# A change to a kernel

A Trainium2 kernel in Tile for eight cores. Each change is traced through the code before it is run; then its result is given, and at the end why.

## The inputs

From the reference program:

~~~python
D_MODEL = 2048
BATCH = 1
SEQ = 256
DEPTH = 1
HEAD_DIM = 128
A_Q_HEADS = 8
A_KV_HEADS = 2
A_WINDOW = 128
A_BLOCK = 128
B_HEADS = 8
GRID_W = 64
B_WIN_R = 8
B_WIN_C = 16
B_QBLK_R = 8
B_QBLK_C = 16
D_FF = 5632
MACARON_W = 0.5
RMS_EPS = 1e-6
NEG_INF = -1e30
A_Q_W = A_Q_HEADS * HEAD_DIM
A_KV_W = A_KV_HEADS * HEAD_DIM
B_W = B_HEADS * HEAD_DIM
IN_PROJ_W = A_Q_W + 2 * A_KV_W + 3 * B_W + 2 * D_MODEL
kernel_name = "hybrid_window_gqa_natten2d_macaron"
_drawn_inputs = setup_float32
def setup_float32(seed: int = 0) -> dict:
    key = jax.random.key(0)
    ks = jax.random.split(key, 20)
    f32 = jnp.float32
    def w(k, shape, fan_in):
        return jax.random.normal(k, shape, f32) * (fan_in ** -0.5)
    def gain(k):
        return 1.0 + 0.05 * jax.random.normal(k, (DEPTH, D_MODEL), f32)
    return {
        "x": jax.random.normal(ks[0], (BATCH, SEQ, D_MODEL), f32),
        "ffn1_pre_g": gain(ks[1]),
        "ffn1_w_in": w(ks[2], (DEPTH, D_MODEL, 2 * D_FF), D_MODEL),
        "ffn1_w_out": w(ks[3], (DEPTH, D_FF, D_MODEL), D_FF),
        "ffn1_post_g": gain(ks[4]),
        "mix_pre_g": gain(ks[5]),
        "w_in": w(ks[6], (DEPTH, D_MODEL, IN_PROJ_W), D_MODEL),
        "b_gate": 0.01 * jax.random.normal(ks[7], (DEPTH, 2 * D_MODEL), f32),
        "sink_a": jax.random.normal(ks[8], (DEPTH, A_Q_HEADS), f32),
        "rpb_b": 0.02 * jax.random.normal(ks[9], (DEPTH, B_HEADS, 2 * B_WIN_R - 1, 2 * B_WIN_C - 1), f32),
        "w_up_a": w(ks[10], (DEPTH, A_Q_W, D_MODEL), A_Q_W),
        "w_up_b": w(ks[11], (DEPTH, B_W, D_MODEL), B_W),
        "w_out": w(ks[12], (DEPTH, D_MODEL, D_MODEL), D_MODEL),
        "mix_post_g": gain(ks[13]),
        "ffn2_pre_g": gain(ks[14]),
        "ffn2_w_in": w(ks[15], (DEPTH, D_MODEL, 2 * D_FF), D_MODEL),
        "ffn2_w_out": w(ks[16], (DEPTH, D_FF, D_MODEL), D_FF),
        "ffn2_post_g": gain(ks[17]),
    }
def setup_float32(seed=0):
    import zlib
    import numpy as np
    out = dict(_drawn_inputs(seed))
    spreads = {}
    factors = {'b_gate': 8.0, 'rpb_b': 6.602, 'ffn2_post_g': 3.582}
    for name, (base, spread) in spreads.items():
        noise = np.random.default_rng([zlib.crc32(name.encode()), seed]).standard_normal(out[name].shape)
        drawn = base * np.exp(spread * noise) if base else spread * noise
        out[name] = __import__('jax').numpy.asarray(drawn.astype(out[name].dtype))
    for name, factor in factors.items():
        out[name] = (out[name] * factor).astype(out[name].dtype)
    return out
def setup_inputs():
    return {k: jnp.asarray(v).astype(jnp.bfloat16) for k, v in setup_float32(0).items()}
~~~

## The kernel

This version passes the check below.

~~~python
import numpy as np
import ml_dtypes
import concourse.bass as bass
from concourse import mybir
BF = mybir.dt.bfloat16
F32 = mybir.dt.float32
ACT = mybir.ActivationFunctionType
ALU = mybir.AluOpType
AX = mybir.AxisListType
NCORE = 8
D = 2048
KC = 16
FSH = 704
EPS = 1e-6
NEG = -1e30
SCALE = 128 ** -0.5
SYNC = mybir.DependencyInfo(mybir.DependencyClass.Sync, mybir.DependencyReason.DATA)
def input_shard_spec():
    c8 = ("core_a", "core_b", "hbm")
    return {
        "ffn1_w_out": (None, c8, None),
        "ffn2_w_out": (None, None, c8),
        "w_out": (None, c8, None),
        "w_up_a": (None, None, c8),
        "w_up_b": (None, None, c8),
    }
def _tables():
    p = np.arange(128)
    ident = np.eye(128, dtype=np.float32)
    anti = ident[::-1].copy()
    sel = (p[:, None] % 16 == np.arange(16)[None, :]).astype(np.float32)
    ones = np.full((128, 128), 1.0 / D, np.float32)
    const = np.concatenate([ident, anti, sel, ones], axis=1)
    q = np.arange(256)
    qc = q % 64
    cs = np.clip(qc - 8, 0, 48)
    valid = (qc[None, :] >= cs[:, None]) & (qc[None, :] < cs[:, None] + 16)
    mb = np.where(valid, 0.0, NEG).astype(np.float32)
    d = np.abs(q[:, None] - q[None, :]).astype(np.float32)
    def rev(m):
        return np.stack([m[0:128][::-1], m[128:256][::-1]], axis=1)
    per = []
    for c in range(8):
        tabs = []
        for s in range(2):
            if c < 4:
                h = 2 * c + s
                tabs.append(rev(np.where(d <= 128, -(2.0 ** -(h + 1)) * d, NEG)))
            else:
                tabs.append(rev(mb))
        tab = np.stack(tabs, axis=1).reshape(128, 1024)
        oh = (p[:, None] == 16 * c + np.arange(16)[None, :]).astype(np.float32)
        fl = np.zeros((128, 4), np.float32)
        fl[:, 0] = 1.0 if c >= 4 else 0.0
        fl[:, 1] = 1.0 if c < 4 else 0.0
        fl[:, 2] = 0.0 if c < 4 else NEG
        per.append(np.concatenate([tab, oh, fl], axis=1))
    per = np.concatenate(per, axis=0)
    return const.astype(ml_dtypes.bfloat16), per.astype(ml_dtypes.bfloat16)
def kernel(tc, ins, outs):
    with tc.sbuf_pool(name="wp", bufs=1) as wp, tc.sbuf_pool(name="ap", bufs=1) as ap, \
            tc.psum_pool(name="ps", bufs=8) as pp:
        with tc.manual_schedule():
            _body(tc, ins, outs, wp, ap, pp)
def _body(tc, ins, outs, wp, ap, pp):
    nc = tc.nc
    out = outs[0]
    const_np, per_np = _tables()
    const_d = nc.inline_tensor(const_np, name="const_tab")
    per_d = nc.inline_tensor(per_np, name="core_tab")
    rpb_pad = nc.dram_tensor("rpb_pad", [14, 128], BF)
    mm = nc.tensor.matmul
    V, S = nc.vector, nc.scalar
    def bank(dt=F32):
        return pp.tile([128, 512 if dt == F32 else 1024], dt, name="bank", tag="bank")
    def st(shape, dt, name, tag=None):
        return ap.tile(shape, dt, name=name, tag=tag or name)
    x0 = st([128, 2, 512], BF, "x0")
    nc.sync.dma_start(out=x0[:], in_=ins["x"][0].rearrange("(t p) d -> p t d", p=128)[:, :, 0:512])
    pid = nc.sync.partition_id()
    gpid = nc.gpsimd.partition_id()
    xr = st([32, D], BF, "xr", "part0")
    for t in range(2):
        nc.gpsimd.dma_start(out=xr[t * 16:(t + 1) * 16, :], in_=ins["x"][0, t * 128:(t + 1) * 128, :][bass.ds(gpid * 16, 16), :])
    rs_recv = [st([128, 4, 512], BF, f"rs{h}") for h in range(2)]
    u2t = [st([128, 8, KC, 16], BF, f"u2_{h}") for h in range(2)]
    r2b = [st([128, 8, 16], F32, f"r2b_{h}") for h in range(2)]
    r3b = [st([128, 8, 16], F32, f"r3b_{h}") for h in range(2)]
    att = [st([128, 8, 256], BF, f"att{i}") for i in range(2)]
    u3 = [a[:].rearrange("p r (c t) -> p r c t", c=KC) for a in att]
    u2 = [u[:] for u in u2t]
    fins = [u[:].rearrange("p r c t -> p r (c t)") for u in u2t]
    hnat = [r[:].rearrange("p a b -> p (a b)") for r in rs_recv]
    r0s = st([128, 8, 32], F32, "r0s")
    sqr = [st([128, 8, 2], F32, f"sqr{h}") for h in range(2)]
    wqkv = wp.tile([128, 3, KC, 256], BF, name="wqkv")
    wflat = wqkv[:].rearrange("p a c f -> p (a c f)")
    hall = wflat[:, 0:10240].rearrange("p (h r k t) -> p h r k t", h=2, r=8, k=5)
    hall5 = wflat[:, 10240:11264].rearrange("p (h a t) -> p h a t", h=2, a=4)
    shared = [t[:] for t in (*rs_recv, *u2t, *r2b, *r3b, *att, *sqr, r0s, wqkv)]
    coll = tc.collective(replica_groups=[list(range(NCORE))], shared_outs=shared, sems=60)
    with coll as cc:
        sem_iter = iter(cc.sems)
        def xfer(out_ap, in_ap, **kw):
            s = next(sem_iter)
            inc = cc.remote_dma_broadcast_einops(out_ap, in_ap, remote_sem=s, **kw)
            cc.wait_inc(s, inc, acquire=[out_ap])
        wlog = []
        def wdma(out_, in_, depth=4, after=None):
            d = nc.sync.dma_start(out=out_, in_=in_)
            if len(wlog) >= depth:
                tc.add_manual_dep(d.ins, wlog[-depth].ins.name, SYNC, reason="depth")
            if after is not None:
                tc.add_manual_dep(d.ins, after.ins.name, SYNC, reason="after")
            wlog.append(d)
        def win_loader(w):
            v = ins[w][0].rearrange("(c p) (two f) -> p c two f", p=128, two=2)
            tiles = []
            def load(c, **kw):
                t = wp.tile([128, 2 * FSH], BF, name=f"win{c}", tag=f"win{c}")
                tiles.append(t)
                wdma(t[:].rearrange("p (a f) -> p a f", a=2), v[:, c, :, bass.ds(pid * FSH, FSH)], **kw)
            return tiles, load
        wo5 = wp.tile([128, D], BF, name="wo5")
        wo = [wp.tile([128, 5, 512], BF, name=f"wo{j}") for j in range(4)]
        w1, load1 = win_loader("ffn1_w_in")
        for c in range(KC):
            load1(c, depth=3 if c < 8 else 4)
        w = ins["ffn1_w_out"]
        wdma(wo5[64:128, :], w[0, 0:64, :])
        for j in range(4):
            wdma(wo[j][:], w[0, 64:704, j * 512:(j + 1) * 512].rearrange("(k p) f -> p k f", p=128))
        wm = ins["w_in"][0].rearrange("(c p) f -> p c f", p=128)
        b4 = pid // 4
        rel = b4 * (pid % 4)
        wg = wp.tile([128, 2, KC, 256], BF, name="wg")
        wup = wp.tile([128, 2, 8, 256], BF, name="wup")
        wout = wp.tile([128, 2, D], BF, name="wout")
        def col_loads(tile, i, off):
            return [(tile[:, i, hh * 4:(hh + 1) * 4, :], wm[:, hh * 4:(hh + 1) * 4, bass.ds(off, 256)]) for hh in range(4)]
        l_qkv, l_g, l_u = [], [], []
        for i, off in enumerate([pid * 256 + b4 * 512, b4 * 1536 + rel * 256 + 1024, b4 * 2304 + rel * 256 + 1280]):
            l_qkv.append(col_loads(wqkv, i, off))
        l_qkv = [l[hh] for hh in range(4) for l in l_qkv]
        for i, off in enumerate([4608, 6656]):
            l_g += col_loads(wg, i, pid * 256 + off)
        for i, n in enumerate(["w_up_a", "w_up_b"]):
            for hh in range(2):
                l_u.append((wup[:, i, hh * 4:(hh + 1) * 4, :], ins[n][0].rearrange("(h p) f -> p h f", p=128)[:, hh * 4:(hh + 1) * 4, :]))
        for i in range(2):
            for hh in range(2):
                l_u.append((wout[:, i, hh * 1024:(hh + 1) * 1024], ins["w_out"][0, i * 128:(i + 1) * 128, hh * 1024:(hh + 1) * 1024]))
        def issue(loads, n, after=None, depth=4):
            for i in range(n):
                wdma(*loads.pop(0), after=after if i == 0 else None, depth=depth)
        issue(l_qkv, 5)
        w2, load2 = win_loader("ffn2_w_in")
        cst = st([128, 400], BF, "cst")
        S.dma_start(out=cst[:, 0:128], in_=const_d[:, 0:128])
        ident, anti, sel, onesd = cst[:, 0:128], cst[:, 128:256], cst[:, 256:272], cst[:, 272:400]
        g0 = st([16, 128], BF, "g0")
        S.dma_start(out=g0[:], in_=ins["ffn1_pre_g"][0, :].rearrange("(c p) -> c p", p=128))
        S.dma_start(out=cst[:, 128:400], in_=const_d[:, 128:400])
        per = st([128, 20], BF, "per")
        tab = st([128, 1024], BF, "tab")
        onehot = per[:, 0:16]
        wtile = st([128, 512], BF, "wtile", "P0")
        V.memset(wtile[:], 0.0)
        onesf = st([128, 128], F32, "onesf")
        V.memset(onesf[:], 1.0)
        epst = st([128, 1], F32, "epst")
        V.memset(epst[:], EPS)
        meanf = st([128, 1], F32, "meanf")
        nc.gpsimd.memset(meanf[:], 1.0 / D)
        mhalf = st([128, 2], F32, "mhalf")
        V.memset(mhalf[:], -0.5)
        dum = st([128, 1], F32, "dum")
        V.memset(dum[:], 1.0)
        def table(func):
            S.activation(dum[:], dum[:], func)
        gpb = st([128, 256], BF, "gpb")
        rpb = st([128, 2, 6, 64], BF, "rpb")
        biasb = st([128, 2, 2, 256], BF, "biasb")
        l_b = [(tab[:], per_d[bass.ds(pid * 128, 128), 0:1024])]
        for s in range(2):
            for a in range(2):
                l_b.append((rpb[a * 64:(a + 1) * 64, s, :, :], bass.AP(rpb_pad, (7 * s + a) * 128, [[1, 64], [128, 6], [1, 64]])))
        l_b.append((gpb[:], ins["ffn2_post_g"][0, bass.ds(pid * 256, 256)].partition_broadcast(128)))
        wb = bank()
        for n in [512] * 7 + [256]:
            mm(wb[:, 0:n], lhsT=wtile[:, 0:128], rhs=wtile[:, 0:n], start=True, stop=True)
        gps0 = bank(BF)
        nc.tensor.transpose(gps0[:, 0:16], g0[:], ident[0:16, 0:16])
        gt0 = st([128, 16], F32, "gt0")
        V.tensor_copy(gt0[:], gps0[:, 0:16])
        u1t = st([128, 4, 2, 128], BF, "u1", "part1")
        u1r = [u2t[i][:].rearrange("p r c t -> p (r c t)")[:, 0:1536].rearrange("p (r c t) -> p r c t", r=8, c=6) for i in range(2)]
        u1 = [u1t[:, c].rearrange("p h n -> p (h n)") for c in range(4)]
        u1 += [u1r[(c - 4) // 6][:, :, (c - 4) % 6, :].rearrange("p r (h u) -> p h r u", h=2) for c in range(4, KC)]
        residT = st([128, 2, KC, 16], F32, "residT")
        resid = [residT[:, t] for t in range(2)]
        for k2 in range(2):
            tp = bank(BF)
            for k in range(2):
                for t in range(2):
                    nc.tensor.transpose(tp[:, k * 256 + t * 128: k * 256 + (t + 1) * 128],
                                        x0[:, t, (2 * k2 + k) * 128:(2 * k2 + k + 1) * 128], ident)
            for k in range(2):
                c = k2 * 2 + k
                src = tp[:, k * 256:(k + 1) * 256]
                if k == 0:
                    V.tensor_scalar(u1[c], src, gt0[:, c:c + 1], None, ALU.mult)
                else:
                    S.activation(u1[c], src, ACT.Copy, scale=gt0[:, c:c + 1])
        def own_rows():
            tp = bank(BF)
            for c in range(KC):
                nc.tensor.transpose(tp[:, c * 32:(c + 1) * 32], xr[:, c * 128:(c + 1) * 128], ident[0:32, 0:32])
            t3 = tp[:, 0:512].rearrange("p (c t) -> p c t", c=KC)
            for i in range(2):
                cs = slice(4 + 6 * i, 10 + 6 * i)
                xa = st([128, 6, 32], BF, f"xa{i}", f"us{i}")
                V.tensor_tensor(xa[:], t3[:, cs, :], gt0[:, cs].unsqueeze(2).to_broadcast([128, 6, 32]), ALU.mult)
                xfer(u1r[i], xa[:], repeat="R p c t -> S p R c t")
            V.tensor_copy(residT[:], t3.rearrange("p c (h u) -> p h c u", h=2))
            sq0 = st([128, KC, 32], F32, "sq0", "ss_")
            S.activation(sq0[:], t3, ACT.Square)
            sr0 = st([128, 32], F32, "sr0")
            V.tensor_reduce(sr0[:], sq0[:].rearrange("p c t -> p t c"), AX.X, ALU.add)
            return sr0
        def own_norm(sr0):
            b = bank()
            mm(b[:, 0:32], lhsT=onesf[:], rhs=sr0[:], start=True, stop=True)
            rt0 = st([128, 32], F32, "rt0")
            S.activation(rt0[:], b[:, 0:32], ACT.Sqrt, bias=epst[:], scale=1.0 / D)
            table(ACT.Silu)
            V.reciprocal(rt0[:], rt0[:])
            xfer(r0s[:], rt0[:], repeat="R p t -> S p R t")
        prs = [bank() for _ in range(5)]
        def in1(c, i):
            for a in range(2):
                o = i * 128 if a == 0 else 768 + i * 128
                mm(prs[i][:, a * 256:(a + 1) * 256], lhsT=w1[c][:, o:o + 128], rhs=u1[c],
                   start=(c == 0 and a == 0), stop=(c == KC - 1), skip_group_check=True)
        K1 = 13
        for c in range(K1):
            if c == 1:
                sr0 = own_rows()
            if c == 4:
                own_norm(sr0)
                nc.gpsimd.memset(wo5[0:64, :], 0.0)
                gn = st([128, 128], BF, "gn")
                V.memset(gn[:], 0.0)
                for i, g in enumerate(["ffn1_post_g", "mix_pre_g", "mix_post_g", "ffn2_pre_g", "ffn2_post_g"]):
                    nc.gpsimd.dma_start(out=gn[i * 16:(i + 1) * 16, :], in_=ins[g][0, :].rearrange("(c p) -> c p", p=128))
                bg = ins["b_gate"][0, :].rearrange("(a f) -> a f", a=2)
                for a in range(2):
                    nc.gpsimd.dma_start(out=gn[80 + 2 * a:82 + 2 * a, :],
                                        in_=bg[a, bass.ds(gpid * 256, 256)].rearrange("(c p) -> c p", p=128))
                g4 = gpid % 4
                nc.gpsimd.dma_start(out=per[:], in_=per_d[bass.ds(gpid * 128, 128), 1024:1044])
                sink0 = st([128, 2], BF, "sink0")
                nc.gpsimd.dma_start(out=sink0[:], in_=ins["sink_a"][0, bass.ds(g4 * 2, 2)].partition_broadcast(128))
                pad = st([14, 128], BF, "pad")
                V.memset(pad[:], 0.0)
                for s in range(2):
                    nc.gpsimd.dma_start(out=pad[7 * s:7 * s + 7, 48:79],
                                        in_=ins["rpb_b"][0, bass.ds(g4 * 2 + s, 1), 4:11, :].rearrange("a r c -> (a r) c"))
                nc.gpsimd.dma_start(out=rpb_pad[:, :], in_=pad[:])
            for i in range(5):
                in1(c, i)
        r0b = st([128, 256], F32, "r0b")
        V.tensor_copy(r0b[:].rearrange("p (h r u) -> p h r u", h=2, r=8), r0s[:].rearrange("p r (h u) -> p h r u", h=2))
        rsz = [st([128, 16], F32, f"rsz{i}") for i in range(2)]
        for i in range(2):
            nc.gpsimd.memset(rsz[i][:], 0.0)
        gps = bank(BF)
        nc.tensor.transpose(gps[:, 0:128], gn[:], ident)
        gt = st([128, 84], F32, "gt")
        V.tensor_copy(gt[:], gps[:, 0:84])
        def gain(i):
            return gt[:, i * 16:(i + 1) * 16]
        def ex(g):
            return g.unsqueeze(2).to_broadcast([128, 16, 16])
        gh = st([128, 3, 16], F32, "gh")
        gg = st([128, 2, 16], F32, "gg")
        for i, (post, wgt) in enumerate([(0, 0.5), (2, 1.0), (4, 0.5)]):
            V.tensor_scalar(gh[:, i, :], gain(post), wgt, None, ALU.mult)
        for i, pre in enumerate([1, 3]):
            V.tensor_tensor(gg[:, i, :], gh[:, i, :], gain(pre), ALU.mult)
        hb = st([128, 4], F32, "hb")
        V.tensor_scalar(hb[:], gt[:, 80:84], 0.5, None, ALU.mult)
        t1 = st([128, 11, 256], BF, "t1", "tt")
        s1 = st([128, 6, 256], BF, "s1", "ss_")
        hh = st([128, 6, 256], BF, "hh")
        V.memset(hh[0:64, 0, :], 0.0)
        def glu1(i):
            V.tensor_tensor(t1[:, 1 + 2 * i:3 + 2 * i, :], prs[i][:].rearrange("p (a n) -> p a n", a=2),
                            r0b[:].unsqueeze(1).to_broadcast([128, 2, 256]), ALU.mult)
            S.activation(s1[64:128, i, :], t1[0:64, 1 + 2 * i, :], ACT.Silu)
            S.activation(s1[0:64, i + 1, :], t1[64:128, 1 + 2 * i, :], ACT.Silu)
        def mul1(i):
            V.tensor_tensor(hh[:, i, :], s1[:, i, :], t1[:, 2 * i, :], ALU.mult)
        for i in range(5):
            for c in range(K1, KC):
                in1(c, i)
            glu1(i)
            if i == 0:
                mx = bank()
                for c in range(KC):
                    mm(mx[:, 0:256], lhsT=w1[c][:, 640:768], rhs=u1[c], start=(c == 0), stop=(c == KC - 1))
                V.tensor_tensor(t1[:, 0, :], mx[:, 0:256], r0b[:], ALU.mult)
                S.activation(s1[64:128, 5, :], t1[0:64, 0, :], ACT.Silu)
                V.tensor_tensor(hh[64:128, 0, :], s1[64:128, 0, :], t1[64:128, 0, :], ALU.mult)
            elif i > 1:
                mul1(i - 1)
        mul1(4)
        mul1(5)
        table(ACT.Sqrt)
        xg = [st([128, KC, 16], F32, f"xg{t}") for t in range(2)]
        def out_mms(half, j):
            b = bank()
            sl = slice(half * 128, (half + 1) * 128)
            def f(k):
                w = wo5[:, j * 512:(j + 1) * 512] if k == 0 else wo[j][:, k - 1, :]
                return lambda: mm(b[:], lhsT=hh[:, k, sl], rhs=w, start=(k == 0), stop=(k == 5))
            return b, [f(k) for k in range(6)]
        marks = {}
        def evac_send(b, part, half, j, scale=None):
            if j % 2 == 1:
                e = S.activation(part[:, j, :], b[:], ACT.Copy, **({} if scale is None else {"scale": scale}))
            elif scale is None:
                e = V.tensor_copy(part[:, j, :], b[:])
            else:
                e = V.tensor_scalar(part[:, j, :], b[:], scale, None, ALU.mult)
            marks["part", half] = e
            xfer(rs_recv[half][:, j, :], part[:, j, :], rearrange="R (S p) f -> S (R p) f")
        def rs_norm(half, stage, nxt):
            rv = rs_recv[half]
            b = bank()
            for c in range(KC):
                mm(b[:, c * 16:(c + 1) * 16], lhsT=rv[:, c // 4, (c % 4) * 128:(c % 4 + 1) * 128], rhs=sel, start=True, stop=True)
            F3 = b[:, 0:256].rearrange("p (c t) -> p c t", c=16)
            sq = st([128, 256], BF, "sq", f"sq{half}")
            S.activation(sq[:], b[:, 0:256], ACT.Square)
            fh = st([128, 16, 16], F32, "fh", f"fh{half}")
            fg = st([128, 16, 16], F32, "fg", f"fg{half}")
            V.tensor_tensor(fg[:], F3, ex(gg[:, stage, :]), ALU.mult)
            yield
            def rsqrt(src, scale, nm):
                rt = st([128, 16], F32, "rt", f"rt{nm}{half}")
                r = st([128, 16], F32, "r", f"r{nm}{half}")
                S.activation(rt[:], src, ACT.Sqrt, bias=epst[:], scale=scale)
                V.reciprocal(r[:], rt[:])
                return r
            def pow_rsqrt(cols, rhs, nm):
                bp = bank()
                for i, a in enumerate(cols):
                    mm(bp[0:16, 0:1], lhsT=a, rhs=rhs, start=(i == 0), stop=(i == len(cols) - 1))
                rp = st([128, 1], F32, "rp", f"r{nm}{half}")
                V.tensor_scalar(rp[0:16, :], bp[0:16, 0:1], EPS, None, ALU.add)
                nc.gpsimd.tensor_tensor(rp[0:16, :], rp[0:16, :], mhalf[0:16, 0:1], ALU.pow)
                rs = rsz[half]
                V.tensor_scalar(rs[0:16, :], sel[0:16, :], rp[0:16, :], None, ALU.mult)
                return rs
            def spread(rs):
                bp = bank()
                mm(bp[:, 0:16], lhsT=onesf[:], rhs=rs[:], start=True, stop=True)
                return bp[:, 0:16]
            ud, rd, nextpre = nxt
            if stage == 0:
                b1 = bank()
                for c in range(KC):
                    mm(b1[:, 0:16], lhsT=onesd, rhs=sq[:, c * 16:(c + 1) * 16], start=(c == 0), stop=(c == KC - 1))
                r1 = rsqrt(b1[:, 0:16], 1.0, "a")[:]
                yield
            else:
                rs = pow_rsqrt([sq[:, c * 16:(c + 1) * 16] for c in range(KC)], onesd[:, 0:1], "a")
                yield
                r1 = spread(rs)
            rb = r1.unsqueeze(1).to_broadcast([128, 16, 16])
            if stage:
                r1s = st([128, 16], F32, "r1s", f"r1s{half}")
                S.activation(r1s[:], r1, ACT.Copy)
            V.tensor_tensor(fg[:], fg[:], rb, ALU.mult)
            us = st([128, 16, 16], BF, "us", f"us{half}")
            for cs in (slice(0, 8), slice(8, 16)):
                marks["us", half, stage] = V.tensor_tensor(us[:, cs, :], fg[:, cs, :], xg[half][:, cs, :], ALU.add)
                xfer(ud[half][:, :, cs, :], us[:, cs, :], repeat="R p c t -> S p R c t")
            yield
            V.tensor_tensor(fh[:], F3, ex(gh[:, stage, :]), ALU.mult)
            if stage:
                rb = r1s[:].unsqueeze(1).to_broadcast([128, 16, 16])
            V.tensor_tensor(fh[:], fh[:], rb, ALU.mult)
            h = resid[half]
            V.tensor_tensor(h, fh[:], h, ALU.add)
            sq2 = st([128, 256], F32, "sq2", f"fh{half}")
            S.activation(sq2[:], h.rearrange("p c t -> p (c t)"), ACT.Square)
            sr = st([128, 16], F32, "sr", f"sr{half}")
            V.tensor_reduce(sr[:], sq2[:].rearrange("p (c t) -> p t c", t=16), AX.X, ALU.add)
            yield
            if stage == 0:
                b2 = bank()
                mm(b2[:, 0:16], lhsT=onesf[:], rhs=sr[:], start=True, stop=True)
                r2 = rsqrt(b2[:, 0:16], 1.0 / D, "b")
            else:
                rs = pow_rsqrt([sr[:]], meanf[:, 0:1], "b")
                yield
                r2 = st([128, 16], F32, "r2c", f"r2c{half}")
                V.tensor_copy(r2[:], spread(rs))
            xfer(rd[half][:], r2[:], repeat="R p t -> S p R t")
            if nextpre is not None:
                V.tensor_tensor(xg[half][:], h, ex(gain(nextpre)), ALU.mult)
            else:
                V.tensor_copy(hbf[:, :, half, :], h)
        def step(g):
            try:
                next(g)
            except StopIteration:
                pass
        def run(fs):
            for f in fs:
                f()
        parts = [st([128, 4, 512], BF, "part", f"part{h}") for h in range(2)]
        first = [out_mms(0, j) for j in range(3)]
        for b, fs in first:
            run(fs[0:4])
        for j in range(4):
            b, fs = first[j] if j < 3 else out_mms(0, j)
            run(fs[4:6] if j < 3 else fs)
            evac_send(b, parts[0], 0, j)
            if j == 1:
                issue(l_qkv, 1, after=marks["part", 0])
                for t in range(2):
                    V.tensor_tensor(xg[t][:], resid[t], ex(gain(1)), ALU.mult)
        issue(l_qkv, 3, after=marks["part", 0])
        nA = rs_norm(0, 0, (u2, r2b, 3))
        nB = rs_norm(1, 0, (u2, r2b, 3))
        for j in range(4):
            b, fs = out_mms(1, j)
            run(fs[0:2])
            if j == 1:
                step(nA)
            run(fs[2:5])
            if j == 1:
                step(nA)
                step(nA)
            run(fs[5:6])
            evac_send(b, parts[1], 1, j)
            if j == 1:
                issue(l_qkv, 3, after=marks["us", 0, 0])
        issue(l_g, 4, after=marks["part", 1])
        issue(l_b, 5)
        vpid = V.partition_id()
        sel1 = (vpid + 6) // 8
        sels = [sel1 * (1 - vpid // 4), sel1]
        q = st([128, 2, 256], BF, "q")
        k = st([128, 2, 256], BF, "k")
        v = st([128, 2, 2, 128], BF, "v")
        def proj(half, i, s, b, o):
            for c in range(KC):
                mm(b[:, o:o + 128], lhsT=wqkv[:, i, c, s * 128:(s + 1) * 128], rhs=u2[half][:, :, c, :],
                   start=(c == 0), stop=(c == KC - 1))
        def rfl(r, half):
            return r[half][:].rearrange("p r t -> p (r t)")
        rq = [st([128, 128], F32, f"rq{half}", f"osb{half}") for half in range(2)]
        def q_evac(half, b):
            sl = slice(half * 128, (half + 1) * 128)
            V.tensor_scalar(rq[half][:], rfl(r2b, half), SCALE, None, ALU.mult)
            V.tensor_tensor(q[:, :, sl], b[:, 0:256].rearrange("p (a n) -> p a n", a=2),
                            rq[half][:].unsqueeze(1).to_broadcast([128, 2, 128]), ALU.mult)
        def kv_evac(half, b):
            sl = slice(half * 128, (half + 1) * 128)
            vT = st([128, 2, 128], BF, "vT", f"vT{half}")
            rf = rfl(r2b, half).unsqueeze(1)
            for s in range(2):
                V.tensor_tensor(k[:, s, sl], b[:, 0:256].rearrange("p (a n) -> p a n", a=2)[:, bass.ds(sels[s], 1), :], rf, ALU.mult)
            for s in range(2):
                V.tensor_tensor(vT[:, s:s + 1, :], b[:, 256:512].rearrange("p (a n) -> p a n", a=2)[:, bass.ds(sels[s], 1), :],
                                rf, ALU.mult)
            return vT
        def vtrans(half, vT):
            b = bank(BF)
            for s in range(2):
                nc.tensor.transpose(b[:, s * 128:(s + 1) * 128], vT[:, s, :], ident)
            S.activation(v[:, half, :, :].rearrange("p a b -> p (a b)"), b[:, 0:256], ACT.Copy)
        tg = st([128, 2, 2, 256], BF, "tg", "tt")
        th = st([128, 2, 2, 256], F32, "th", "x0")
        gb_ = {}
        def gates(half, a, m, lo=0, hi=KC, evac=True):
            if m == 0 and lo == 0:
                gb_[half, a] = bank()
            b = gb_[half, a]
            for c in range(lo, hi):
                mm(b[:, m * 128:(m + 1) * 128], lhsT=wg[:, a, c, m * 128:(m + 1) * 128], rhs=u2[half][:, :, c, :],
                   start=(c == 0), stop=(c == KC - 1))
            if m == 1 and evac and hi == KC:
                gates_evac(half, a)
        def gates_evac(half, a):
            b = gb_[half, a]
            sl = slice(half * 128, (half + 1) * 128)
            V.tensor_tensor(tg[:, a, :, sl], b[:, 0:256].rearrange("p (m n) -> p m n", m=2),
                            rfl(r2b, half).unsqueeze(1).to_broadcast([128, 2, 128]), ALU.mult)
        def gate_tanh(half, a):
            sl = slice(half * 128, (half + 1) * 128)
            for m in range(2):
                S.activation(th[:, a, m, sl], tg[:, a, m, sl], ACT.Tanh, bias=hb[:, 2 * a + m:2 * a + m + 1], scale=0.5)
        def scores(T):
            b = bank()
            for s in range(2):
                o = b[:, s * 256:(s + 1) * 256]
                mm(o, lhsT=anti, rhs=biasb[:, s, T, :], start=True, stop=False)
                mm(o, lhsT=q[:, s, T * 128:(T + 1) * 128], rhs=k[:, s, :], start=False, stop=True)
            mx_ = st([128, 2], F32, f"mx{T}")
            V.tensor_reduce(mx_[:], b[:].rearrange("p (s k) -> p s k", s=2), AX.X, ALU.max)
            nm = st([128, 2], F32, f"nm{T}")
            V.scalar_tensor_tensor(nm[:], mx_[:], -1.0, nsink[:], ALU.mult, ALU.min)
            return b, nm
        def softmax(T, b, nm):
            P = st([128, 2, 256], BF, f"P{T}")
            den = st([128, 2], F32, f"den{T}")
            es = st([128, 2], F32, f"es{T}")
            V.tensor_tensor(es[:], nm[:], sink[:], ALU.add)
            for s in range(2):
                S.activation(P[:, s, :], b[:, s * 256:(s + 1) * 256], ACT.Exp, bias=nm[:, s:s + 1], accum_out=den[:, s:s + 1])
                if s == 0:
                    S.activation(es[:], es[:], ACT.Exp)
            return P, den, es
        def soften(P, den, es):
            V.tensor_tensor(den[:], den[:], es[:], ALU.add)
            V.reciprocal(den[:], den[:])
            for s in range(2):
                V.tensor_scalar(P[:, s, :], P[:, s, :], den[:, s:s + 1], None, ALU.mult)
            return P
        def ptrans(T, P):
            b = bank(BF)
            for s in range(2):
                for kt in range(2):
                    nc.tensor.transpose(b[:, (2 * s + kt) * 128:(2 * s + kt + 1) * 128], P[:, s, kt * 128:(kt + 1) * 128], ident)
            PT = st([128, 2, 2, 128], BF, f"PT{T}", ["fg0", "r0b"][T])
            if T == 0:
                S.activation(PT[:].rearrange("p a b c -> p (a b c)"), b[:, 0:512], ACT.Copy)
            else:
                V.tensor_copy(PT[:].rearrange("p a b c -> p (a b c)"), b[:, 0:512])
            return PT
        def pv(T, PT):
            b = bank()
            for s in range(2):
                for kt in range(2):
                    mm(b[:, s * 128:(s + 1) * 128], lhsT=v[:, kt, s, :], rhs=PT[:, s, kt, :], start=(kt == 0), stop=(kt == 1))
            osb = st([128, 256], BF, f"osb{T}")
            marks["osb", T] = V.tensor_copy(osb[:], b[:, 0:256]) if T == 0 else S.activation(osb[:], b[:, 0:256], ACT.Copy)
            xfer(att[T][:], osb[:], repeat="R p n -> S p R n")
        mT = st([128, 2, 256], BF, "mT", "ss_")
        gy = st([128, 2, 2, 256], F32, "gy", "x1")
        def up(half, m, between=None, n=None, at=1):
            sl = slice(half * 128, (half + 1) * 128)
            b = bank()
            for a in range(2):
                for i in range(8):
                    hp, s = i // 2, i % 2
                    mm(b[:, a * 128:(a + 1) * 128], lhsT=wup[:, a, i, m * 128:(m + 1) * 128],
                       rhs=att[half][:, 4 * a + hp, s * 128:(s + 1) * 128], start=(i == 0), stop=(i == 7))
                if between and a == at == 0:
                    between(n)
            V.scalar_tensor_tensor(gy[:, :, m, sl], th[:, :, m, sl], 1.0,
                                   b[:, 0:256].rearrange("p (a n) -> p a n", a=2), ALU.add, ALU.mult)
            (nc.gpsimd if between else V).tensor_tensor(mT[:, m, sl], gy[:, 0, m, sl], gy[:, 1, m, sl], ALU.add)
            if between and at == 1:
                between(n)
        def mix_out(half):
            part = st([128, 4, 512], BF, "part", f"part{half}")
            bs = [bank() for _ in range(4)]
            for kt in range(2):
                for j in range(4):
                    mm(bs[j][:], lhsT=mT[:, kt, half * 128:(half + 1) * 128], rhs=wout[:, kt, j * 512:(j + 1) * 512],
                       start=(kt == 0), stop=(kt == 1))
            for j in range(4):
                evac_send(bs[j], part, half, j, scale=0.5)
        bq, bkv = bank(), bank()
        for c in range(KC):
            for i in range(6):
                d, o = (bq, i * 128) if i < 2 else (bkv, i * 128 - 256)
                mm(d[:, o:o + 128], lhsT=wqkv[:, i // 2, c, (i % 2) * 128:(i % 2 + 1) * 128], rhs=u2[0][:, :, c, :],
                        start=(c == 0 and i in (0, 2)), stop=(c == KC - 1), skip_group_check=True)
            if c in (0, 5):
                step(nA)
            if c in (7, 9):
                step(nB)
            if c == 9:
                step(nB)
        l_rest = l_g + l_u + l_b
        issue(l_rest, 2, after=marks["us", 1, 0], depth=7)
        issue(l_rest, 4, depth=4)
        issue(l_rest, len(l_rest) - 1, depth=3)
        issue(l_rest, 1, depth=4)
        load2(0, depth=5)
        step(nB)
        gates(0, 0, 0)
        q_evac(0, bq)
        vTA = kv_evac(0, bkv)
        b = bank()
        proj(1, 1, 0, b, 0)
        step(nB)
        proj(1, 1, 1, b, 128)
        fl = st([128, 4], F32, "fl")
        V.tensor_copy(fl[:], per[:, 16:20])
        def bias(T):
            for s in range(2):
                V.scalar_tensor_tensor(biasb[:, s, T, :], rpb[:, s, 2 - 2 * T:6 - 2 * T, :].rearrange("p r k -> p (r k)"), fl[:, 0:1],
                                       tab[:, (2 * s + T) * 256:(2 * s + T + 1) * 256], ALU.mult, ALU.add)
        bias(0)
        sink = st([128, 2], F32, "sink")
        V.tensor_scalar(sink[:], sink0[:], fl[:, 1:2], fl[:, 2:3], ALU.mult, ALU.add)
        nsink = st([128, 2], F32, "nsink")
        V.tensor_scalar(nsink[:], sink[:], -1.0, None, ALU.mult)
        bias(1)
        table(ACT.Exp)
        proj(1, 2, 0, b, 256)
        vtrans(0, vTA)
        proj(1, 2, 1, b, 384)
        vTB = kv_evac(1, b)
        b = bank()
        proj(1, 0, 0, b, 0)
        e0 = softmax(0, *scores(0))
        proj(1, 0, 1, b, 128)
        q_evac(1, b)
        P0 = soften(*e0)
        vtrans(1, vTB)
        gates(0, 0, 1, evac=False)
        l1 = scores(1)
        gates(0, 1, 0, 0, 4)
        PT0 = ptrans(0, P0)
        e1 = softmax(1, *l1)
        gates(0, 1, 0, 4, 12)
        pv(0, PT0)
        for c in range(1, 4):
            load2(c, after=marks["osb", 0])
        gates_evac(0, 0)
        P1 = soften(*e1)
        gates(0, 1, 0, 12)
        gates(0, 1, 1)
        gate_tanh(0, 0)
        gates(1, 0, 0, 0, 4)
        PT1 = ptrans(1, P1)
        gates(1, 0, 0, 4, 12)
        gate_tanh(0, 1)
        pv(1, PT1)
        load2(4, after=marks["osb", 1], depth=3)
        gates(1, 0, 0, 12)
        gates(1, 0, 1)
        gate_tanh(1, 0)
        up(0, 0)
        up(0, 1)
        mix_out(0)
        hbf = st([128, KC, 2, 16], BF, "hbf", "k")
        nA = rs_norm(0, 1, (u3, r3b, None))
        nB = rs_norm(1, 1, (u3, r3b, None))
        for c in range(5, 9):
            load2(c, after=marks["part", 0], depth=3)
        gates(1, 1, 0)
        gates(1, 1, 1)
        step(nA)
        gate_tanh(1, 1)
        up(1, 0, step, nA, at=0)
        up(1, 1, step, nA, at=0)
        table(ACT.Silu)
        for c in range(9, KC):
            load2(c, depth=3, after=marks["us", 0, 1] if c == 9 else None)
        mix_out(1)
        wv = ins["ffn2_w_out"][0].rearrange("(r f) n -> r f n", r=8)
        w5 = wo5[:, 0:1024].rearrange("p (a n) -> p a n", a=4)
        wo_ = [wo[r // 2][:].rearrange("p k f -> p (k f)")[:, (r % 2) * 1280:(r % 2 + 1) * 1280].rearrange("p (k n) -> p k n", k=5)
               for r in range(8)]
        def load_w2o(after):
            for r in range(8):
                wdma(wo_[r], wv[r, 64:704, :].rearrange("(k p) n -> p k n", p=128), after=after if r == 0 else None)
            for a in range(4):
                wdma(w5[:, a, :], wv[:, a * 16:(a + 1) * 16, :], depth=6)
        t2 = st([128, 2, 11, 128], BF, "t2", "tt")
        s2 = st([128, 2, 6, 128], BF, "s2", "ss_")
        groups = [(0, 4), (4, 8), (8, 11)]
        def lw2(c, n):
            o = 640 if n == 0 else ((n - 1) // 2 * 128 if n % 2 else 768 + (n - 2) // 2 * 128)
            return w2[c][:, o:o + 128]
        def glu2(half, g, b):
            lo, hi = groups[g]
            n = hi - lo
            sl = slice(half * 128, (half + 1) * 128)
            t, s = t2[:, half], s2[:, half]
            V.tensor_tensor(t[:, lo:hi, :], b[:, 0:n * 128].rearrange("p (a n) -> p a n", a=n),
                            rfl(r3b, half).unsqueeze(1).to_broadcast([128, n, 128]), ALU.mult)
            if g == 0:
                S.activation(s[64:128, 5, :], t[0:64, 0, :], ACT.Silu)
            for i in [[0, 1], [2, 3], [4]][g]:
                S.activation(s[64:128, i, :], t[0:64, 1 + 2 * i, :], ACT.Silu)
                S.activation(s[0:64, i + 1, :], t[64:128, 1 + 2 * i, :], ACT.Silu)
            if g == 0:
                hl = st([128, 128], BF, "hl", f"us{half}")
                V.tensor_tensor(hl[64:128, :], s[64:128, 0, :], t[64:128, 0, :], ALU.mult)
            ks = [[1], [2, 3], [4, 5]][g]
            for kk in ks:
                V.tensor_tensor(hh[:, kk, sl], s[:, kk, :], t[:, 2 * kk, :], ALU.mult)
            if g == 0:
                xfer(hall5[:, half], hl[64:128, :].rearrange_multi_partition("(a p) t -> a p t", a=4), repeat="R a p t -> S (R p) a t")
            xfer(hall[:, half, :, ks[0] - 1:ks[-1], :], hh[:, ks[0]:ks[-1] + 1, sl], repeat="R p k t -> S p R k t")
        bs = [bank() for _ in groups]
        for c in range(KC):
            for n in range(11):
                mm(bs[n // 4][:, (n % 4) * 128:(n % 4 + 1) * 128], lhsT=lw2(c, n), rhs=u3[0][:, :, c, :],
                   start=(c == 0 and n % 4 == 0), stop=(c == KC - 1), skip_group_check=True)
            if c in (1, 4, 5):
                step(nA)
            if c in (6, 8, 10):
                step(nB)
            if c == 10:
                step(nB)
                load_w2o(marks["us", 1, 1])
        step(nB)
        step(nB)
        for g in range(3):
            glu2(0, g, bs[g])
        for g, (lo, hi) in enumerate(groups):
            b = bank()
            for i in range(hi - lo):
                for c in range(KC):
                    mm(b[:, i * 128:(i + 1) * 128], lhsT=lw2(c, lo + i), rhs=u3[1][:, :, c, :],
                       start=(c == 0), stop=(c == KC - 1))
            glu2(1, g, b)
            if g == 0:
                tps = [bank(BF) for _ in range(2)]
                hn = st([32, D], BF, "hn", "part0")
                for c in range(KC):
                    nc.tensor.transpose(tps[c // 8][0:32, (c % 8) * 128:(c % 8 + 1) * 128],
                                        hbf[:, c, :, :].rearrange("p a t -> p (a t)"), ident)
                S.activation(hn[:, 0:1024], tps[0][0:32, :], ACT.Copy)
                S.activation(hn[:, 1024:2048], tps[1][0:32, :], ACT.Copy)
            if g == 1:
                for half in range(2):
                    xfer(hnat[half], hn[half * 16:(half + 1) * 16, :], repeat="R p f -> S (R p) f")
        table(ACT.Sqrt)
        epsd = st([128, 1], F32, "epsd")
        V.memset(epsd[:], D * EPS)
        gp = st([128, 256], F32, "gp", "q")
        V.tensor_scalar(gp[:], gpb[:], 0.5 * D ** 0.5, None, ALU.mult)
        fgs = [st([128, 256], BF, f"fgs{h}", f"P{h}") for h in range(2)]
        ssl = [st([128, 2], F32, f"ssl{h}") for h in range(2)]
        sjunk = st([128, 256], BF, "sjunk", "osb0")
        V.memset(ssl[0][:], 0.0)
        def out2(half, lo, hi, early=False):
            b = bank()
            tiles = [(hall5[:, half, a, :], w5[:, a, lo:hi]) for a in range(4)]
            tiles += [(hall[:, half, r, k, :], wo_[r][:, k, lo:hi]) for k in range(5) for r in range(8)]
            for i, (l, r) in enumerate(tiles):
                mm(b[:, lo:hi], lhsT=l, rhs=r, start=(i == 0), stop=(i == len(tiles) - 1))
            if early:
                return b
            out2_send(half, lo, hi, b)
        def out2_send(half, lo, hi, b):
            S.activation(sjunk[:, lo:hi], b[:, lo:hi], ACT.Square, accum_out=ssl[half][:, (lo > 0):(lo > 0) + 1])
            marks["fgs"] = V.tensor_tensor(fgs[half][:, lo:hi], b[:, lo:hi], gp[:, lo:hi], ALU.mult)
            if hi == 256:
                xfer(sqr[half][:], ssl[half][:], repeat="R p f -> S p R f")
            xfer(fins[half][:, :, lo:hi], fgs[half][:, lo:hi], repeat="R p f -> S p R f")
        def finish(half):
            s = st([128, 1], F32, f"fs{half}")
            V.tensor_reduce(s[:], sqr[half][:].rearrange("p a b -> p (a b)"), AX.X, ALU.add)
            rt = st([128, 1], F32, f"frt{half}")
            S.activation(rt[:], s[:], ACT.Sqrt, bias=epsd[:])
            r = st([128, 1], F32, f"fr{half}")
            V.reciprocal(r[:], rt[:])
            y = st([128, D], BF, f"y{half}", f"x{half}")
            F = fins[half].rearrange("p r f -> p (r f)")
            tmp = st([128, 1024], BF, f"ft{half}", ["part1", "tab"][half])
            o = out[0, half * 128:(half + 1) * 128, :]
            q_ = [slice(i * 512, (i + 1) * 512) for i in range(4)]
            for i in (2, 3):
                S.activation(tmp[:, (i - 2) * 512:(i - 1) * 512], F[:, q_[i]], ACT.Copy, scale=r[:])
            for i in range(2):
                V.scalar_tensor_tensor(y[:, q_[i]], F[:, q_[i]], r[:], hnat[half][:, q_[i]], ALU.mult, ALU.add)
            nc.gpsimd.tensor_tensor(y[:, q_[2]], tmp[:, 0:512], hnat[half][:, q_[2]], ALU.add)
            return o, y, q_, tmp
        def last_add(half, y, q_, tmp):
            V.tensor_tensor(y[:, q_[3]], tmp[:, 512:1024], hnat[half][:, q_[3]], ALU.add)
        def store(o, y, q_, engs, after=None):
            for i, e in enumerate(engs):
                d = e.dma_start(out=o[:, q_[i]], in_=y[:, q_[i]])
                if after is not None:
                    tc.add_manual_dep(d.ins, after.ins.name, SYNC, reason="later")
        out2(0, 0, 256)
        b1 = out2(1, 0, 192, early=True)
        *ya, tmp = finish(0)
        out2_send(1, 0, 192, b1)
        last_add(0, *ya[1:], tmp)
        out2(1, 192, 256)
        store(*ya, [nc.sync] * 4, after=marks["fgs"])
        *yb, tmp = finish(1)
        last_add(1, *yb[1:], tmp)
        store(*yb, [nc.sync, nc.sync, nc.gpsimd, nc.scalar])
~~~

## The check

Each version is built for the chip and then run in the instruction-level simulator with its race detector on. The run must end, and the outputs must be finite and agree with the reference within bounds. A version can fail by a data race, a semaphore race, a deadlock, NaN or inf, wrong values, a read of memory that it has not written, or a refusal by the build. The simulator fills memory that was never written with NaN and refuses most reads of bytes that still belong to an earlier tile. Tile gives a tile its slot at its first write; tiles of one tag take their slots in the order in which the code first writes them, while other ready work may be reordered; a deadlock over slots is found when the kernel is built.

## Change 1, to the kernel above

~~~diff
--- before.py
+++ after.py
@@ -379,14 +379,14 @@
                 yield
                 r1 = spread(rs)
             rb = r1.unsqueeze(1).to_broadcast([128, 16, 16])
-            if stage:
-                r1s = st([128, 16], F32, "r1s", f"r1s{half}")
-                S.activation(r1s[:], r1, ACT.Copy)
             V.tensor_tensor(fg[:], fg[:], rb, ALU.mult)
             us = st([128, 16, 16], BF, "us", f"us{half}")
             for cs in (slice(0, 8), slice(8, 16)):
                 marks["us", half, stage] = V.tensor_tensor(us[:, cs, :], fg[:, cs, :], xg[half][:, cs, :], ALU.add)
                 xfer(ud[half][:, :, cs, :], us[:, cs, :], repeat="R p c t -> S p R c t")
+            if stage:
+                r1s = st([128, 16], F32, "r1s", f"r1s{half}")
+                S.activation(r1s[:], r1, ACT.Copy)
             yield
             V.tensor_tensor(fh[:], F3, ex(gh[:, stage, :]), ALU.mult)
             if stage:
@@ -562,10 +562,13 @@
                     mm(b[:, a * 128:(a + 1) * 128], lhsT=wup[:, a, i, m * 128:(m + 1) * 128],
                        rhs=att[half][:, 4 * a + hp, s * 128:(s + 1) * 128], start=(i == 0), stop=(i == 7))
                 if between and a == at == 0:
+                    if m == 1:
+                        V.scalar_tensor_tensor(gy[:, 0, m, sl], th[:, 0, m, sl], 1.0, b[:, 0:128], ALU.add, ALU.mult)
                     between(n)
-            V.scalar_tensor_tensor(gy[:, :, m, sl], th[:, :, m, sl], 1.0,
-                                   b[:, 0:256].rearrange("p (a n) -> p a n", a=2), ALU.add, ALU.mult)
-            (nc.gpsimd if between else V).tensor_tensor(mT[:, m, sl], gy[:, 0, m, sl], gy[:, 1, m, sl], ALU.add)
+            a0 = 1 if between and m == 1 else 0
+            V.scalar_tensor_tensor(gy[:, a0:2, m, sl], th[:, a0:2, m, sl], 1.0,
+                                   b[:, a0 * 128:256].rearrange("p (a n) -> p a n", n=128), ALU.add, ALU.mult)
+            (nc.gpsimd if between and m == 0 else V).tensor_tensor(mT[:, m, sl], gy[:, 0, m, sl], gy[:, 1, m, sl], ALU.add)
             if between and at == 1:
                 between(n)
         def mix_out(half):
@@ -594,7 +597,6 @@
         issue(l_rest, 4, depth=4)
         issue(l_rest, len(l_rest) - 1, depth=3)
         issue(l_rest, 1, depth=4)
-        load2(0, depth=5)
         step(nB)
         gates(0, 0, 0)
         q_evac(0, bq)
@@ -632,22 +634,19 @@
         gates(0, 1, 0, 0, 4)
         PT0 = ptrans(0, P0)
         e1 = softmax(1, *l1)
-        gates(0, 1, 0, 4, 12)
+        gates(0, 1, 0, 4)
         pv(0, PT0)
-        for c in range(1, 4):
+        for c in range(4):
             load2(c, after=marks["osb", 0])
         gates_evac(0, 0)
         P1 = soften(*e1)
-        gates(0, 1, 0, 12)
         gates(0, 1, 1)
         gate_tanh(0, 0)
         gates(1, 0, 0, 0, 4)
         PT1 = ptrans(1, P1)
-        gates(1, 0, 0, 4, 12)
+        gates(1, 0, 0, 4)
         gate_tanh(0, 1)
         pv(1, PT1)
-        load2(4, after=marks["osb", 1], depth=3)
-        gates(1, 0, 0, 12)
         gates(1, 0, 1)
         gate_tanh(1, 0)
         up(0, 0)
@@ -656,7 +655,7 @@
         hbf = st([128, KC, 2, 16], BF, "hbf", "k")
         nA = rs_norm(0, 1, (u3, r3b, None))
         nB = rs_norm(1, 1, (u3, r3b, None))
-        for c in range(5, 9):
+        for c in range(4, 9):
             load2(c, after=marks["part", 0], depth=3)
         gates(1, 1, 0)
         gates(1, 1, 1)
@@ -709,14 +708,12 @@
             for n in range(11):
                 mm(bs[n // 4][:, (n % 4) * 128:(n % 4 + 1) * 128], lhsT=lw2(c, n), rhs=u3[0][:, :, c, :],
                    start=(c == 0 and n % 4 == 0), stop=(c == KC - 1), skip_group_check=True)
-            if c in (1, 4, 5):
+            if c in (1, 3, 5):
                 step(nA)
-            if c in (6, 8, 10):
+            if c in (6, 7, 9, 11, 13):
                 step(nB)
-            if c == 10:
-                step(nB)
+            if c == 9:
                 load_w2o(marks["us", 1, 1])
-        step(nB)
         step(nB)
         for g in range(3):
             glu2(0, g, bs[g])
~~~

### Trace

1. Hunks in order.
- `rs_norm`: the `r1s` copy (ScalarE, PSUM bank of `spread` to SBUF tag `r1s{half}`) moves below the two `us`/`xfer` pairs.
- `up`: for half 1, m=1, the a=0 half of `gy` is computed before `between(n)`, the a=1 half later; the `mT` add for m=1 moves from GpSimd to VectorE.
- `load2(0, depth=5)` is removed; `load2` ranges become 0..3 after `osb 0`, 4..8 after `part 0`, 9..15 unchanged. Tags `win0`..`win15`.
- `gates(0,1,0)` and `gates(1,0,0)` are split 0..4 and 4..16 instead of three ways.
- FFN2 loop: `nA` steps at 1,3,5; `nB` at 6,7,9,11,13; `load_w2o` at c=9; one trailing `step(nB)` removed.

2. `r1s`. Is it written before its reader? The writer is `S.activation(r1s[:], r1, ACT.Copy)`, still before the `yield`; the reader is `rb = r1s[:].unsqueeze(1)...` after that yield. The bank behind `r1` is written by `mm(bp[:, 0:16], ...)`, then read by VectorE in `fg*rb` and by ScalarE in the copy. The Trainium skill's PSUM page says two engines reading one bank × quadrant collide, so they need ordering. Both are Tile-tracked accesses of one tensor on one bank, and Tile serializes a same-bank pair of two engines. The tile now has ScalarE as its last accessor, so the slot frees a little later. Nothing before the copy needs that slot: `us` and `xfer` allocate no bank. Closed.

3. `up` operands. In half 1 the calls are `up(1, 0, step, nA, at=0)` and `up(1, 1, step, nA, at=0)`. At m=0: the condition `a == at == 0` holds at a=0, the inner `if m == 1` does not, `between` runs, then the a=1 matmuls; a0=0 and `b[:, 0:256]` with n=128 gives [128,2,128], matching `gy[:, 0:2, 0, sl]`. At m=1: `gy[:, 0, 1, sl]`, `th[:, 0, 1, sl]` and `b[:, 0:128]` are all [128,128]; afterwards a0=1, `b[:, 128:256]` gives [128,1,128], matching `gy[:, 1:2, 1, sl]`. Half 0 has `between` None, so a0=0 for both m and VectorE adds, as formerly. Each instruction has one PSUM input. `b` is F32, and the outputs are in SBUF.

4. Are the `th` bytes written in time? `th[:, 0, 1, 128:256]` comes from `gate_tanh(1, 0)`, before `up(0, 0)`; `th[:, 1, ...]` from `gate_tanh(1, 1)`, before `up(1, 0)`. Closed.

5. Can the early read of `b[:, 0:128]` meet PE's write of `b[:, 128:256]`? The bank is the same, so the a=1 matmuls must wait for VectorE. Tile's same-bank serialization supplies that. The a=1 first matmul has `start=True` and clears the bank's written-bits, but the a=0 group closed at i=7 and nothing adds to it again; the skill's PSUM page says clearing leaves data intact. Does the wait form a cycle? PE: a=0, `spread` matmul, a=1. VectorE: `gy` a=0, `fg*rb`, two `us`, `gy` a=1, `mT`. `gy` a=0 needs PE a=0; `fg*rb` needs the spread; a=1 needs `gy` a=0; `gy` a=1 needs PE a=1. All edges run forward. The spread needs `rs`, produced in the second segment during `up(1, 0)`. No cycle.

6. `mT` on VectorE for m=1: both F32 inputs start at partition 0, in SBUF, output BF in SBUF; legal, with no cross-quadrant inputs. Its reader is `mix_out(1)`, after it. The m=0 add stays on GpSimd and writes another column range of the tile. Closed.

7. Gates. `gates(0, 1, 0, 4)` binds lo=4, hi=16; `m == 0 and lo == 0` fails, so no new bank is made and `gb_[0, 1]` from the 0..4 call is reused. Trips: c=0 with start in the first call, c=4 and c=15 with stop in the second. Evacuation occurs only at `gates(0, 1, 1)`. `gates(1, 0, 0, 4)` behaves likewise. The m=1 group starts after m=0 is closed, so its bit clear harms nothing. The first writes of banks keep their sequence: gb(0,1), ptrans 0, pv 0, gb(1,0), ptrans 1, pv 1. The extra matmuls ahead of `pv` need only `wg` and `u2[half]`; `u2[1]` was already read by `proj(1, ...)`. Closed.

8. Weight loads. Coverage is 0..3, 4..8, 9..15: sixteen loads, appended in order, so `w2[c]` indexes rightly. `marks["osb", 0]` is set in `pv(0)` above its loop; `marks["part", 0]` is replaced by `mix_out(0)` above the loop of 4..8; `marks["us", 0, 1]` is set at the third `nA` step inside `up(1, 1)`. Could the loads hold up their own marks? `part 0` needs `mT`, `wup` and `wout`, all loaded from `l_rest` earlier on the queue. `us 0 1` needs `rs_recv[0]` from all cores, which needs only `mix_out(0)`. None needs `w2`. The old contents `w1[c]` were read in FFN1 and their release is Tile's. Removing `after=marks["osb", 1]` drops only pacing, since that mark orders nothing else. Closed.

9. Steps of `rs_norm` at stage 1: yields after `fg`; after pow "a"; after `us`; after `sr`; after pow "b". That is six segments. `nA`: one before `gate_tanh(1, 1)`, two in `up`, three at c=1,3,5: six. `nB`: c=6,7,9,11,13 is five, plus one remaining `step(nB)`: six. The final segment sends `r2` to `r3b[1]` and fills `hbf[:, :, 1, :]`, before `glu2(1, ...)` and the `hn` transposes. Complete.

10. Is `marks["us", 1, 1]` present for `load_w2o` at c=9? Segment 1 at c=6, 2 at c=7, 3 at c=9, and `step(nB)` stands above the `if c == 9`. The key exists; `marks["us", 1, 0]` is a different key. That DMA follows all sixteen `load2` in the queue, so PE at c=9 does not wait for it. `us 1 1` needs PE only up to c=9, whose weights have no later dependence. No hang.

11. Banks in the loop: `bs` holds 3. `nA`'s F3 lasts to c=1, then bp at c=3 and the spread at c=5. `nB`: F3 from c=6 to c=11, bp at c=7, spread at c=9, bp at c=13, spread after. At most 3+1+2 live, plus `mix_out(1)` banks at the start: 3+1+4 = 8, and those four drain through `evac_send`, which needs no bank. Closed.

12. Remote writes. `us` of half 1 lands in `att[1]` on each core. It needs `rs_recv[1]` from all cores, sent after `mT`, hence after the `up(1, ...)` reads of `att[1]`; the m=1 add on VectorE preserves that chain. The `xfer` calls keep their number and order, so each semaphore still serves one transfer. How `wait_inc` is placed is not printed.

13. Weighing: no fault was met. The riskiest new access is VectorE's read of `b[:, 0:128]` with PE about to write the same bank; Tile's same-bank ordering of the a=1 `mm(b[:, a * 128:...` closes it. The step counts, the other place where a slip would hide, come to six for each generator. The forecast is that it passes.

Verdict before the run: it passes the check (chance of passing: 91 in 100).

### Result

The version passed the check.

## Why change 1 passed

A near version read memory that it had not written, or went out of bounds:

~~~text
concourse.bass_interp.WorkerFailure: Worker process crashed during simulation: 1 (exit code 1), 2 (exit code 1), 3 (exit code 1), 4 (exit code 1), 5 (exit code 1), 6 (exit code 1), 7 (exit code 1), 8 (exit code 1)
Worker 1 raised RuntimeError: Attempt to read data for sbuf tensor r3b_1_121 (id: 15) accessed memory that's uninitialized
(The other workers' errors are in this exception's `raised`, and on stderr.)
~~~

From that version to this one:

~~~diff
--- before.py
+++ after.py
@@ -711,5 +711,5 @@
             if c in (1, 3, 5):
                 step(nA)
-            if c in (6, 7, 9, 11):
+            if c in (6, 7, 9, 11, 13):
                 step(nB)
             if c == 9:
~~~

The change most easily breaks in the count of `step(nB)` calls. At stage 1 `rs_norm` has five `yield`s on its path, so six segments. The last holds `xfer(rd[half][:], r2[:], repeat="R p t -> S p R t")`, the only writer of `r3b[1]`, and `V.tensor_copy(hbf[:, :, half, :], h)`. `step` advances one segment and swallows `StopIteration`, so a surplus call is harmless and a missing one is silent.

This version has five steps, at `if c in (6, 7, 9, 11, 13):`, plus one trailing `step(nB)`: six. The kernel before the change had three at 6, 8, 10, one more at `c == 10`, and two after the loop: also six.

The near version lists `(6, 7, 9, 11)`: four plus one is five. The sixth segment is never traced, so nothing sends to `r3b[1]` and no wait guards it. `glu2(1, ...)` still reads `rfl(r3b, half)`; the message names `r3b_1_121` but no instruction, and `glu2` is the only code that reads `r3b`, so that is the read reported. The half-1 columns of `hbf` would also be unwritten at the `hn` transposes (not run). The rule, one trip per segment, comes from the code.

On a chip. No chip run of this version is shown, and a pass in the simulator leaves that open.

The trace in hindsight. The forecast was right. Step 9 decided it: six segments, six `nA` steps (one, two, three) and six `nB` steps (five and one), with the final send of `r2` to `r3b[1]` before `glu2(1, ...)`. The near version's message confirms that count by dropping one. One clause of step 8 is false: `mT` is not loaded from `l_rest` but computed by `up`; only `wup` and `wout` are loaded, and the step's conclusion stands. Steps 2 and 5 rest on Tile ordering any same-bank pair of two engines; the clean simulator run agrees with that. Step 12 left the placing of `wait_inc` open: it only declares the count, and this core's later accesses of the acquired buffer wait for it, which is why a send never traced leaves the reader of `r3b[1]` with nothing to wait for.

To carry over. When steps of a hand-driven generator are moved, count its `yield`s on the path taken and match every `step` call against them; with `StopIteration` swallowed, one call too few silently drops the last segment's writes, so check who reads them.
